# Two-layer attention trunk with memory attention, gated convolutional feed-forward and RMS norms

A Trainium2 kernel in Tile, and a series of changes to it. Each change is traced through the code, then its result is given.

The kernel keeps activations transposed in SBUF and splits the fp32 operands of its main products into a rounded high part and a low remainder, so that a product becomes several float32r matmuls accumulated in PSUM. Weights arrive as chunks through `stream`: `self.sp` loads them into seven `raw` buffers, `self.act` copies the high part and `self.dve` subtracts the low part into a three-deep ring. Side work such as norms, constants, memory loading and attention pairs runs as Python generators that `tick` advances while the main loop traces matmuls, two ticks for each 1024-column chunk in the attention projections. The `Ordered` wrapper chains every engine's instructions in the order in which they are traced, and Tile adds data dependencies and slot waits. A dry run first collects the list of weight chunks, and the second run emits the instructions.

## The inputs

The reference program's inputs, by name, type and shape:

~~~text
x: float32 [1, 256, 2048]
mem: float32 [1, 256, 2048]
positions: int32 [1, 256]
rel_bias: float32 [32, 32]
attn_norm: float32 [2, 2048]
mem_norm: float32 [2, 2048]
w_mem_kv: float32 [2, 2048, 1024]
ffn_norm: float32 [2, 2048]
ffn_w_up: float32 [2, 2048, 11264]
ffn_conv_w: float32 [2, 3, 11264]
ffn_conv_b: float32 [2, 11264]
ffn_w_down: float32 [2, 5632, 2048]
final_norm: float32 [2048]
sb_w_in: float32 [1, 2048, 6656]
sb_w_out: float32 [1, 2560, 2048]
fox_w_in: float32 [1, 2048, 6672]
fox_b_f: float32 [1, 16]
fox_w_out: float32 [1, 2560, 2048]
swa_w_in: float32 [0, 2048, 3072]
swa_sinks: float32 [0, 32]
swa_w_out: float32 [0, 2560, 2048]
mla_w_in: float32 [0, 2048, 1344]
mla_q_norm: float32 [0, 512]
mla_w_uq: float32 [0, 512, 3072]
mla_kv_norm: float32 [0, 256]
mla_w_ukv: float32 [0, 256, 4096]
mla_w_out: float32 [0, 2560, 2048]
~~~

## The kernel

This version passes the check below.

~~~python
from contextlib import ExitStack
import concourse.bass as bass
import concourse.tile as tile
from concourse import mybir
from concourse._compat import with_exitstack
F32 = mybir.dt.float32
F32R = mybir.dt.float32r
BF16 = mybir.dt.bfloat16
AF = mybir.ActivationFunctionType
ALU = mybir.AluOpType
AX = mybir.AxisListType
P = 128
T = 256
HD = 128
MH = 4
EPS = 1e-6
SCALE = HD ** -0.5
NEG = -1e30
CW = 1024
SPARE = 7
AHEAD = 2
SHIFT = 16
RAW = 7
def thirds(nf):
    a = (nf + 2) // 3
    b = (nf - a + 1) // 2
    return [a, b, nf - a - b]
class Nothing:
    def __getattr__(self, name):
        return self
    def __call__(self, *args, **kwargs):
        return self
    def __getitem__(self, key):
        return self
class Ordered:
    def __init__(self, tc, engine):
        self.tc, self.engine, self.last = tc, engine, None
    def __getattr__(self, name):
        op = getattr(self.engine, name)
        def issue(*args, **kwargs):
            r = op(*args, **kwargs)
            if self.last is not None:
                self.tc.add_manual_dep(r.ins, self.last,
                                       mybir.DependencyInfo(mybir.DependencyClass.NoSync,
                                                            mybir.DependencyReason.DATA), reason="order")
            self.last = r.ins.name
            return r
        return issue
class Late:
    def __init__(self, trunk, items, lo, hi):
        self.trunk, self.items, self.lo, self.hi = trunk, items, lo, hi
    def __len__(self):
        return self.hi - self.lo
    def __iter__(self):
        for i in range(self.lo, self.hi):
            self.trunk.need(self.items, i + 1)
            yield self.items[i]
class Trunk:
    def __init__(self, ctx, tc, a, out, chunks):
        self.a, self.out = a, out
        self.KT = a["xT"].shape[1]
        self.NH = a["wq0"].shape[0]
        self.NF = a["wg0"].shape[0]
        self.chunks, self.moving, self.dry = (*chunks, False) if chunks is not None else ([], set(), True)
        if self.dry:
            no = Nothing()
            self.sp = self.act = self.dve = self.pool = self.pe = no
            self.cp = self.rawp = self.wp = self.padp = self.bigp = self.slots = no
            self.pairp = self.vp = self.sm = self.rp = self.acc = self.zp = self.misc = no
        else:
            nc = tc.nc
            self.sp, self.act, self.dve, self.pool, self.pe = (
                Ordered(tc, e) for e in (nc.sync, nc.scalar, nc.vector, nc.gpsimd, nc.tensor))
            pool = lambda n, b, **k: ctx.enter_context(tc.tile_pool(name=n, bufs=b, **k))
            psum = dict(space=bass.MemoryType.PSUM)
            self.padp = pool("pad", 1)
            self.bigp = pool("big", 1)
            self.wp = pool("w", 1)
            self.slots = pool("slots", MH + max(self.NH, self.KT) + SPARE)
            self.vp = pool("v", 1)
            self.pairp = pool("pair", 3)
            self.rawp = pool("raw", RAW)
            self.cp = pool("const", 1)
            self.sm = pool("small", 2)
            self.rp = pool("rp", 2)
            self.acc = pool("acc", 4, **psum)
            self.zp = pool("zp", 1, **psum)
            self.misc = pool("misc", 2, **psum)
        self.n = 0
        self.bg = []
        self.chunk = self.loaded = self.copied = 0
        self.raws, self.ws, self.subs = {}, {}, []
    def nm(self, s):
        self.n += 1
        return f"{s}_{self.n}"
    def slot(self, dt=F32R, n=2 * T):
        return self.slots.tile([P, 2 * T], dt, tag="slot", name=self.nm("s"))[:, :n]
    def pair(self, dt=F32):
        return self.pairp.tile([P, 2, 384], dt, tag="pair", name=self.nm("p"))
    def small(self, tag, shape):
        return self.sm.tile(shape, F32, tag=tag, name=self.nm(tag))
    def acc_bank(self):
        return self.acc.tile([P, 2 * T], F32, tag="acc", name=self.nm("acc"))
    def misc_bank(self):
        return self.misc.tile([P, 2 * T], F32, tag="misc", name=self.nm("misc"))
    def pair_bank(self):
        return self.zp.tile([P, 2, 2 * T], F32, tag="zp", name=self.nm("zp"))
    def load(self, name, shape):
        t = self.cp.tile(shape, F32, tag=name, name=name)
        self.act.dma_start(t, self.a[name])
        return t
    def filled(self, name, value, n=P):
        t = self.cp.tile([P, n], F32, tag=name, name=name)
        self.pool.memset(t, value)
        return t
    def triangle(self, name, dt, op, inside, outside, cm, step, blocks=(0,)):
        n = (blocks[-1] + 1) * P
        t = self.slot(F32, n)
        self.pool.memset(t, inside)
        for b in blocks:
            d = t[:, b * P:(b + 1) * P]
            self.pool.affine_select(out=d, in_=d, compare_op=op, fill=outside, base=0, pattern=[[step, P]],
                                    channel_multiplier=cm)
        yield 1
        r = self.cp.tile([P, n], dt, tag=name, name=name)
        self.dve.tensor_copy(r, t)
        setattr(self, name, r)
    def consts(self):
        self.gains = self.load("gains", [P, 7, self.KT])
        self.mhalf = self.filled("mhalf", -0.5, 2)
        warm = self.small("ms", [P, 2])
        self.act.copy(warm, self.mhalf)
        self.ones = self.filled("ones", 1.0)
        self.ident = self.filled("ident", 0.0)
        self.pool.affine_select(out=self.ident, in_=self.ident, compare_op=ALU.not_equal, fill=1.0, base=0,
                                pattern=[[-1, P]], channel_multiplier=1)
    def late_consts(self):
        cp = self.cp
        self.identb = cp.tile([P, P], BF16, tag="identb", name="identb")
        self.dve.tensor_copy(self.identb, self.ident)
        self.negones = cp.tile([P, P], F32R, tag="negones", name="negones")
        self.dve.tensor_scalar(out=self.negones, in0=self.ones, scalar1=-1.0, scalar2=None, op0=ALU.mult)
        yield
        yield from self.triangle("negL", F32R, ALU.is_ge, -1.0, 0.0, 1, -1)
        yield
        yield from self.triangle("mcausal", BF16, ALU.is_ge, 0.0, NEG, 1, -1, (0, 1))
        yield
        yield from self.triangle("U", F32, ALU.is_ge, 1.0, 0.0, -1, 1)
        yield
        self.fsum = cp.tile([P, P], F32, tag="fsum", name="fsum")
        self.pool.memset(self.fsum, 0.0)
        for r in range(0, 6 * self.NH, self.NH):
            for i in range(2):
                d = self.fsum[:, r:r + self.NH]
                self.pool.affine_select(out=d, in_=d, compare_op=ALU.not_equal, fill=1.0, base=-i * self.NH,
                                        pattern=[[-1, self.NH]], channel_multiplier=1)
        yield 3
        heads, self.gate_rows = [], []
        for i, name in enumerate(("queries", "keys")):
            t = cp.tile([P, self.NH], F32, tag=name, name=name)
            self.pool.memset(t, 0.0)
            for b in (0, 32, 64):
                self.pool.affine_select(out=t, in_=t, compare_op=ALU.not_equal, fill=1.0, base=-b - i * self.NH,
                                        pattern=[[-1, self.NH]], channel_multiplier=1)
            heads.append(t)
        yield 2
        for t, name in zip(heads, ("in_queries", "in_keys")):
            r = cp.tile([P, 1], F32, tag=name, name=name)
            self.dve.tensor_reduce(out=r, in_=t, axis=AX.X, op=ALU.add)
            self.gate_rows.append(r)
        self.head_rows = cp.tile([P, self.NH], F32, tag="head_rows", name="head_rows")
        self.dve.tensor_tensor(out=self.head_rows, in0=heads[0], in1=heads[1], op=ALU.add)
        yield 20
        self.bf = self.load("bf", [P, P])
        self.cw = self.load("convw", [P, 2, 3, 2 * self.NF])
        self.cb = self.load("convb", [P, 2, 2 * self.NF])
    def spawn(self, gen, delay=-1):
        self.bg.append([0, gen])
        if delay < 0:
            self.step(self.bg[-1])
        else:
            self.bg[-1][0] = delay
    def step(self, job):
        try:
            job[0] += next(job[1]) or 0
        except StopIteration:
            self.bg.remove(job)
    def tick(self):
        for job in list(self.bg):
            if job[0] > 0:
                job[0] -= 1
            else:
                self.step(job)
        for sub in self.subs:
            sub()
        self.subs = []
    def need(self, res, n):
        while len(res) < n:
            self.tick()
    def drain(self):
        while self.bg:
            self.tick()
    def load_chunk(self, i, pieces=1):
        src = self.chunks[i]
        n = src.shape[-1]
        raw = self.rawp.tile([P, CW], F32, tag="raw", name=self.nm("raw"))[:, :n]
        for j in range(pieces):
            s = slice(j * n // pieces, (j + 1) * n // pieces)
            self.sp.dma_start(raw[:, s], src[:, s])
        self.raws[i] = raw
    def weight(self, name, i):
        return self.wp.tile([P, CW + (SHIFT if name == "wl" else 0)], F32R, tag=f"{name}{i % (AHEAD + 1)}",
                            name=self.nm(name))
    def shift(self, i):
        return 0 if i in self.moving else SHIFT
    def split_pieces(self, i, pieces):
        raw = self.raws.pop(i)
        n = raw.shape[-1]
        wh, wl = self.weight("wh", i)[:, :n], self.weight("wl", i)[:, self.shift(i):self.shift(i) + n]
        self.ws[i] = (wh, wl)
        for j in range(pieces):
            s = slice(j * n // pieces, (j + 1) * n // pieces)
            self.act.copy(wh[:, s], raw[:, s])
            yield lambda s=s: self.dve.tensor_tensor(out=wl[:, s], in0=raw[:, s], in1=wh[:, s].bitcast(F32),
                                                     op=ALU.subtract)
    def split_chunk(self, i):
        self.subs.extend(self.split_pieces(i, 1))
    def stream(self, src, moving=False):
        if self.dry:
            if moving:
                self.moving.add(len(self.chunks))
            self.chunks.append(src)
            return Nothing(), Nothing()
        i = self.chunk
        self.chunk += 1
        last = len(self.chunks)
        last_load = min(i + AHEAD + RAW, self.loaded + 2, last)
        while self.loaded < last_load:
            self.load_chunk(self.loaded)
            self.loaded += 1
        while self.copied < min(i + AHEAD + 1, last):
            self.split_chunk(self.copied)
            self.copied += 1
        return self.ws.pop(i)
    def mm(self, out, l, r, start=False, stop=False):
        self.pe.matmul(out, l, r, start=start, stop=stop, skip_group_check=True)
    def mm3(self, out, lh, ll, rh, rl, start, stop):
        self.mm(out, lh, rh, start, False)
        self.mm(out, lh, rl, False, False)
        self.mm(out, ll, rh, False, stop)
    def colmm(self, ps, w, c0, acts, start, stop):
        wh, wl = w
        for i, x in enumerate(acts):
            s = slice((c0 + i) * P, (c0 + i + 1) * P)
            last = stop and i == len(acts) - 1
            self.mm(ps, wh[:, s], x, start and i == 0, last)
            self.mm(ps[:, :T], wl[:, s], x[:, :T], False, last)
            if i % 4 == 3 or i == len(acts) - 1:
                self.tick()
    def col_job(self, src, acts):
        per = CW // P
        for c in range(0, len(acts), per):
            part = acts[c:c + per]
            w = self.stream(src[:, c * P:(c + len(part)) * P])
            if c == 0:
                ps = self.acc_bank()
            self.colmm(ps, w, 0, part, c == 0, c + per >= len(acts))
        return ps
    def row_job(self, src, acts, before=None):
        nch = src.shape[0]
        for c in range(nch):
            wh, wl = self.stream(src[c], True)
            if before:
                before(c + 2)
            if c == 0:
                pss = [self.acc_bank() for _ in range(2)]
            for i in range(2):
                x = acts[2 * c + i]
                s = slice(i * 512, (i + 1) * 512)
                first, last = c == i == 0, c == nch - 1 and i == 1
                if before:
                    for j, (at, w) in enumerate(((0, wh), (T, wh), (0, wl))):
                        for b in range(2):
                            self.mm(pss[b], x[:, at + b * P:at + (b + 1) * P], w[:, s], first and j == 0,
                                    last and j == 2)
                else:
                    for b in range(2):
                        self.mm3(pss[b], x[:, b * P:(b + 1) * P], x[:, T + b * P:T + (b + 1) * P],
                                 wh[:, s], wl[:, s], first, last)
                self.tick()
        return pss
    def high(self, dst, src):
        self.act.copy(dst, src)
    def low(self, dst, src, high):
        self.dve.tensor_tensor(out=dst, in0=src, in1=high.bitcast(F32), op=ALU.subtract)
    def gain_high(self, dst, x, g):
        self.act.activation(dst[:, :T], x, AF.Copy, scale=g)
    def gain_low(self, dst, x, g):
        self.dve.scalar_tensor_tensor(out=dst[:, T:], in0=x, scalar=g, in1=dst[:, :T].bitcast(F32),
                                      op0=ALU.mult, op1=ALU.subtract)
    def new_ssq(self):
        return [self.rp.tile([P, T], F32, tag="ssq", name=self.nm("ssq"), bufs=1)]
    def square(self, ssq, x, k):
        sq = ssq[0] if k == 0 else self.slot(F32, T)
        self.act.activation(sq, x, AF.Square)
        return sq
    def add_square(self, ssq, sq, k):
        if k > 0:
            self.pool.tensor_tensor(out=ssq[0], in0=ssq[0], in1=sq, op=ALU.add)
        if k == self.KT - 1:
            ssq.append(None)
    def row_norm(self, name, out, lead):
        n = self.KT * P // 512
        part = self.small("part", [P, 2, n])
        row = self.bigp.tile([P, n, 512], F32, tag="memv", name=self.nm("row"))
        raws = [row[:, q] for q in range(n)]
        raws += [self.bigp.tile([P, 512], F32, tag=f"memk{q}", name=self.nm("row")) for q in range(n)]
        for j in range(2 * n + lead):
            if j < 2 * n:
                self.sp.dma_start(raws[j], self.a[name][j // n][:, j % n * 512:(j % n + 1) * 512])
            if j >= lead:
                i = j - lead
                self.act.activation(raws[i], raws[i], AF.Square, accum_out=part[:, i // n, i % n:i % n + 1])
            yield
        total, ms, rcol = (self.small(t, [P, 2]) for t in ("total", "ms", "rcol"))
        self.dve.tensor_reduce(out=total, in_=part, axis=AX.X, op=ALU.add)
        self.dve.tensor_scalar(out=ms, in0=total, scalar1=1.0 / (self.KT * P), scalar2=EPS, op0=ALU.mult, op1=ALU.add)
        self.pool.tensor_tensor(out=rcol, in0=ms, in1=self.mhalf, op=ALU.pow)
        yield 1
        out.append(rcol)
    def rnorm(self, ssq, res, scaled=False, rcol=None):
        if rcol is None:
            while len(ssq) < 2:
                yield
            yield 1
            ps = self.misc_bank()
            for b in range(2):
                self.mm(ps[:, b:b + 1], ssq[0][:, b * P:(b + 1) * P], self.ones[:, 0:1], b == 0, True)
            yield
            ms = self.small("ms", [P, 2])
            self.dve.tensor_scalar(out=ms, in0=ps[:, 0:2], scalar1=1.0 / (self.KT * P), scalar2=EPS,
                                   op0=ALU.mult, op1=ALU.add)
            rcol = [self.small("rcol", [P, 2])]
            self.pool.tensor_tensor(out=rcol[0], in0=ms, in1=self.mhalf, op=ALU.pow)
            yield
        while not rcol:
            yield
        rcol = rcol[0]
        res.append(rcol)
        yield
        ps = self.misc_bank()
        for b in range(2):
            self.mm(ps[:, b * P:(b + 1) * P], rcol[:, b:b + 1].to_broadcast([P, P]), self.ident, b == 0, True)
        yield
        rB = self.rp.tile([P, T], F32, tag="rB", name=self.nm("rB"))
        self.act.copy(rB, ps[:, :T])
        res.append(rB)
        if scaled:
            rBs = self.rp.tile([P, T], F32, tag="rBs", name=self.nm("rBs"), bufs=1)
            self.dve.tensor_scalar(out=rBs, in0=rB, scalar1=SCALE, scalar2=None, op0=ALU.mult)
            res.append(rBs)
    def halves(self, ps, rB):
        t = self.slot(F32, T)
        self.act.copy(t, ps[:, T:])
        self.dve.tensor_tensor(out=t, in0=ps[:, :T], in1=t, op=ALU.add)
        self.dve.tensor_tensor(out=t, in0=t, in1=rB, op=ALU.mult)
        return t
    def scaled_split(self, dst, ps, res, i):
        while len(res) <= i:
            yield
        t = self.halves(ps, res[i])
        yield
        self.high(dst[:, :T], t)
        yield
        self.low(dst[:, T:], t, dst[:, :T])
    def row_split(self, dst, pss, res):
        while not res:
            yield
        rcol = res[0]
        for b in range(2):
            s = rcol[:, b:b + 1]
            self.act.activation(dst[:, b, 0], pss[b], AF.Copy, scale=s)
            yield
            self.dve.scalar_tensor_tensor(out=dst[:, b, 1], in0=pss[b], scalar=s, in1=dst[:, b, 0].bitcast(F32),
                                          op0=ALU.mult, op1=ALU.subtract)
    def tri_values(self, v, hs, a_h, a_l, os_):
        ps = self.misc_bank()
        for i in range(2):
            q = ps[:, i * T:(i + 1) * T]
            h, l = a_h[:, i], a_l[:, i]
            self.mm3(q, v[:, 0, 0, hs[i]], v[:, 0, 1, hs[i]], h[:, :T], l[:, :T], i == 0, True)
            self.mm3(q[:, P:], v[:, 1, 0, hs[i]], v[:, 1, 1, hs[i]], h[:, T:], l[:, T:], False, True)
        yield from self.outputs(ps, os_)
    def outputs(self, ps, os_):
        yield
        for i, o in enumerate(os_):
            self.high(o[:, :T], ps[:, i * T:(i + 1) * T])
        yield
        for i, o in enumerate(os_):
            self.low(o[:, T:], ps[:, i * T:(i + 1) * T], o[:, :T])
    def strict(self, t):
        for b in (0, 2):
            d = t[:, :, b * P:(b + 1) * P]
            self.pool.affine_select(out=d, in_=d, compare_op=ALU.is_gt, fill=0.0, base=0,
                                    pattern=[[0, 2], [1, P]], channel_multiplier=-1)
    def sb_pair(self, qs, ks, v, hs, os_):
        z = self.pair_bank()
        for i in range(2):
            q, k = qs[i], ks[i]
            self.mm3(z[:, i, :T], k[:, :P], k[:, T:T + P], q[:, :T], q[:, T:], True, True)
            self.mm3(z[:, i, T:384], k[:, P:T], k[:, T + P:], q[:, P:T], q[:, T + P:], False, True)
        zz = z[:, :, :384]
        yield
        sp = self.pair()
        self.act.activation(sp, zz, AF.Abs)
        yield
        self.act.activation(sp, sp, AF.Exp, scale=-1.0)
        yield
        self.act.activation(sp, sp, AF.Ln, bias=1.0)
        yield
        self.dve.scalar_tensor_tensor(out=sp, in0=zz, scalar=0.0, in1=sp, op0=ALU.max, op1=ALU.add)
        yield
        self.strict(sp)
        yield
        sh, sl = self.pair(F32R), self.pair(F32R)
        self.high(sh, sp)
        yield
        self.low(sl, sp, sh)
        yield 1
        for i in range(2):
            for s in (sh[:, i], sl[:, i]):
                self.mm(z[:, i, :384], self.negL, s, stop=True)
                self.mm(z[:, i, P:T], self.negones, s[:, T:], stop=True)
        yield
        w = self.pair()
        self.act.activation(w, zz, AF.Exp)
        yield
        self.strict(w)
        yield
        ah, al = self.pair(F32R), self.pair(F32R)
        self.high(ah, w)
        yield
        self.low(al, w, ah)
        yield
        yield from self.tri_values(v, hs, ah, al, os_)
    def softmax(self, s, w, parts):
        n = len(parts)
        nmx, den, rec = (self.small(t, [P, 4]) for t in ("nmx", "den", "rec"))
        for i, (h, c) in enumerate(parts):
            self.dve.tensor_reduce(out=nmx[:, i:i + 1], in_=s[:, h, c], axis=AX.X, op=ALU.max, negate=True)
        yield
        for i, (h, c) in enumerate(parts):
            self.act.activation(w[h][:, c], s[:, h, c], AF.Exp, bias=nmx[:, i:i + 1], accum_out=den[:, i:i + 1])
        yield
        self.dve.reciprocal(rec[:, :n], den[:, :n])
        for i, (h, c) in enumerate(parts):
            self.dve.tensor_scalar(out=w[h][:, c], in0=w[h][:, c], scalar1=rec[:, i:i + 1], scalar2=None,
                                   op0=ALU.mult)
        yield 1
    def fox_gates(self, xg, res):
        KT, NH = self.KT, self.NH
        n = KT * NH
        raw = self.slot(F32, n).rearrange("p (k h) -> p k h", h=NH)
        self.sp.dma_start(raw, self.a["wf"])
        while len(res) < 3:
            yield
        rcol = res[0]
        W = 2 * NH
        wfs = []
        for k in range(0, KT, 4):
            wf = self.slot()
            parts = wf.rearrange("p (k r a h) -> p k r a h", k=4, a=2, h=NH)
            src = raw[:, k:k + 4].unsqueeze(2).to_broadcast([P, 4, P // W, NH])
            self.high(parts[:, :, :, 0], src)
            yield
            self.low(parts[:, :, :, 1], src, parts[:, :, :, 0])
            wfs.append(wf)
        yield
        ps = self.misc_bank()
        for k in range(KT):
            self.mm(ps, wfs[k // 4][:, k % 4 * P:(k % 4 + 1) * P], xg[k], k == 0, k == KT - 1)
            if k % 4 == 3:
                yield
        fall = self.slot(F32)
        self.act.copy(fall, ps)
        yield
        ps = self.misc_bank()
        for b in range(2):
            for i in range(2):
                self.mm(ps[:, b * P:(b + 1) * P], fall[:, i * T + b * P:i * T + (b + 1) * P], self.fsum,
                        b == i == 0, i == 1)
        yield
        f, e, low = (self.slot(F32, T).rearrange("p (b r) -> p b r", b=2) for _ in range(3))
        for b in range(2):
            self.dve.scalar_tensor_tensor(out=f[:, b], in0=ps[:, b * P:(b + 1) * P], scalar=rcol[:, b:b + 1],
                                          in1=self.bf, op0=ALU.mult, op1=ALU.add)
        yield
        self.act.activation(e, f, AF.Abs)
        self.act.activation(e, e, AF.Exp, scale=-1.0)
        yield
        self.act.activation(e, e, AF.Ln, bias=1.0)
        self.dve.scalar_tensor_tensor(out=low, in0=f, scalar=0.0, in1=f, op0=ALU.max, op1=ALU.subtract)
        yield
        self.dve.tensor_tensor(out=e, in0=e, in1=low, op=ALU.add)
        yield 2
        ps = self.misc_bank()
        self.mm(ps[:, :P], e[:, 0], self.U, True, True)
        self.mm(ps[:, P:T], e[:, 0], self.ones, False, False)
        self.mm(ps[:, P:T], e[:, 1], self.U, False, True)
        yield
        c, rest = self.slot(F32, T), self.slot(F32, T)
        self.act.copy(c, ps[:, :T])
        yield
        hi, mid = self.slot(BF16, T), self.slot(BF16, T)
        c3 = self.slot(BF16, T)
        self.dve.tensor_copy(hi, c)
        self.dve.tensor_tensor(out=rest, in0=c, in1=hi, op=ALU.subtract)
        self.dve.tensor_copy(mid, rest)
        yield
        self.dve.tensor_tensor(out=c3, in0=rest, in1=mid, op=ALU.subtract)
        self.dve.tensor_copy(c3[0:32], hi[0:32])
        self.dve.tensor_copy(c3[32:64], mid[32:64])
        yield
        queries, keys = self.gate_rows
        neg = self.small("neg", [P, 1])
        self.dve.tensor_scalar(out=neg, in0=queries, scalar1=-1.0, scalar2=None, op0=ALU.mult)
        ck, cq = (self.cp.tile([P, T], BF16, tag=n, name=n) for n in ("ck", "cq"))
        self.dve.tensor_scalar(out=ck, in0=c3, scalar1=keys[:, 0:1], scalar2=queries[:, 0:1],
                               op0=ALU.mult, op1=ALU.add)
        self.dve.tensor_scalar(out=cq, in0=c3, scalar1=neg[:, 0:1], scalar2=keys[:, 0:1],
                               op0=ALU.mult, op1=ALU.add)
        self.gates = [ck, cq]
    def fox_pair(self, qs, ks, v, hs, os_, h0):
        while not self.gates:
            yield
        ck, cq = self.gates
        ch = self.slot(BF16).rearrange("p (i q) -> p i q", i=2)
        for i in range(2):
            self.dve.tensor_scalar(out=ch[:, i], in0=cq, scalar1=self.head_rows[:, h0 + i:h0 + i + 1], scalar2=None,
                                   op0=ALU.mult)
        yield
        s = self.pair_bank()
        q0, q1, d = slice(0, P), slice(P, T), slice(T, 384)
        for i in range(2):
            q, k, z = qs[i], ks[i], s[:, i]
            self.mm3(z[:, :T], q[:, q1], q[:, T + P:], k[:, :T], k[:, T:], True, True)
            self.mm3(z[:, d], q[:, q0], q[:, T:T + P], k[:, q0], k[:, T:T + P], False, True)
            self.mm(z[:, :T], ch[:, i, q1], ck, stop=True)
            self.mm(z[:, d], ch[:, i, q0], ck[:, q0], stop=True)
            self.mm(z[:, P:384], self.identb, self.mcausal, stop=True)
        yield
        w = self.pair()
        yield from self.softmax(s, [w[:, i] for i in range(2)],
                                [(i, c) for i in range(2) for c in (slice(0, T), d)])
        pt = self.pair_bank()
        for i in range(2):
            for dst, src in ((0, 2), (1, 0), (2, 1)):
                self.pe.transpose(pt[:, i, dst * P:(dst + 1) * P], w[:, i, src * P:(src + 1) * P], self.ident)
        yield
        ph, pl = self.pair(F32R), self.pair(F32R)
        self.high(ph, pt[:, :, :384])
        yield
        self.low(pl, pt[:, :, :384], ph)
        yield
        yield from self.tri_values(v, hs, ph, pl, os_)
    def mem_pair(self, qs, h0, os_):
        s = self.pair_bank()
        for i in range(2):
            q, k = qs[i], self.memk[h0 + i]
            for b in range(2):
                self.mm3(s[:, i, b * T:(b + 1) * T], q[:, b * P:(b + 1) * P], q[:, T + b * P:T + (b + 1) * P],
                         k[:, :T], k[:, T:], b == 0, True)
        yield
        w = [self.slot(F32) for _ in range(2)]
        yield from self.softmax(s, w, [(i, slice(b * T, (b + 1) * T)) for i in range(2) for b in range(2)])
        pt = self.pair_bank()
        for i in range(2):
            for m in range(2):
                for b in range(2):
                    self.pe.transpose(pt[:, i, m * T + b * P:m * T + (b + 1) * P],
                                      w[i][:, b * T + m * P:b * T + (m + 1) * P], self.ident)
        yield
        ph, pl = [self.slot() for _ in range(2)], [self.slot() for _ in range(2)]
        for i in range(2):
            self.high(ph[i], pt[:, i])
        yield
        for i in range(2):
            self.low(pl[i], pt[:, i], ph[i])
        yield
        ps = self.misc_bank()
        for i in range(2):
            hs = slice((h0 + i) * HD, (h0 + i + 1) * HD)
            for m in range(2):
                mt = slice(m * T, (m + 1) * T)
                self.mm3(ps[:, i * T:(i + 1) * T], self.memv[:, m, 0, hs], self.memv[:, m, 1, hs],
                         ph[i][:, mt], pl[i][:, mt], i == m == 0, m == 1)
        yield from self.outputs(ps, os_)
    def then(self, gen, done, items):
        yield from gen
        done.extend(items)
    def mem_load(self, l, xm):
        KT = self.KT
        raws = {}
        for k in range(0, KT + 4, 2):
            if k < KT:
                raws[k] = self.slot(F32)
                self.sp.dma_start(raws[k], self.a["memT"][:, k:k + 2, :].rearrange("p a t -> p (a t)"))
            if k < 4:
                yield 3
                continue
            for j in range(2):
                m = k - 4 + j
                src = raws[k - 4][:, j * T:(j + 1) * T]
                g = self.gains[:, 2 + l, m:m + 1]
                t = self.slot()
                self.gain_high(t, src, g)
                yield
                self.gain_low(t, src, g)
                xm.append(t)
            if l == 0:
                yield
    def mem_norm(self, rcol):
        res = []
        yield from self.rnorm(None, res, False, rcol)
        self.mrcol = self.cp.tile([P, 2], F32, tag="mrcol", name="mrcol")
        self.mrB = self.cp.tile([P, T], F32, tag="mrB", name="mrB")
        yield
        self.dve.tensor_copy(self.mrcol, res[0])
        self.dve.tensor_copy(self.mrB, res[1])
        self.mres.extend([self.mrcol, self.mrB])
    def mem_kv(self, l, xm):
        a = self.a
        self.need(xm, self.KT)
        self.memk = []
        for h in range(MH):
            ps = self.col_job(a[f"wmk{l}"][h], xm)
            t = self.bigp.tile([P, 2 * T], F32R, tag=f"memk{h}", name=self.nm("memk"))
            self.spawn(self.scaled_split(t, ps, self.mres, 1))
            self.memk.append(t)
        pss = self.row_job(a[f"wmv{l}"], xm)
        self.memv = self.bigp.tile([P, 2, 2, 512], F32R, tag="memv", name=self.nm("memv"))
        self.spawn(self.row_split(self.memv, pss, self.mres))
    def mixer(self, l, ssq, before=None):
        a, xg = self.a, self.xg
        os_, om, xm, res = [], [], [], []
        if before:
            xcol, mcol = [], []
            self.spawn(self.rnorm(None, res, True, xcol), 15)
            self.spawn(self.row_norm("xR", xcol, 8), 0)
            self.spawn(self.row_norm("memR", mcol, 13), 18)
            self.spawn(self.mem_norm(mcol), 30)
            self.spawn(self.late_consts(), 3)
        else:
            self.spawn(self.rnorm(ssq, res, True), 2)
        self.spawn(self.mem_load(l, xm), 12 if before else 3)
        if l == 1:
            self.spawn(self.fox_gates(xg, res), 0)
        for g in range(self.NH // 4):
            pss = self.row_job(a[f"wv{l}"][g], xg, before if g == 0 else None)
            v = self.vp.tile([P, 2, 2, 512], F32R, tag="v", name=self.nm("v"))
            self.spawn(self.row_split(v, pss, res))
            for p in range(2):
                qs, ks, hs, oo = [], [], [], []
                for i in range(2):
                    h = 4 * g + 2 * p + i
                    for name, dst, r in (("wq", qs, 2), ("wk", ks, 1)):
                        ps = self.col_job(a[f"{name}{l}"][h], xg)
                        dst.append(self.slot())
                        self.spawn(self.scaled_split(dst[-1], ps, res, r))
                    hs.append(slice((2 * p + i) * HD, (2 * p + i + 1) * HD))
                    oo.append(self.slot())
                os_.extend(oo)
                if l == 0:
                    self.spawn(self.sb_pair(qs, ks, v, hs, oo), 2)
                else:
                    self.spawn(self.fox_pair(qs, ks, v, hs, oo, 4 * g + 2 * p), 1)
            if g == 0:
                self.mem_kv(l, xm)
        for p in range(MH // 2):
            qs, oo = [], []
            for i in range(2):
                ps = self.col_job(a[f"wqm{l}"][2 * p + i], xg)
                qs.append(self.slot())
                self.spawn(self.scaled_split(qs[-1], ps, res, 2))
                oo.append(self.slot())
            self.spawn(self.then(self.mem_pair(qs, 2 * p, oo), om, oo), 4 if p else 5)
        return os_, om
    def project(self, parts, done):
        for n0 in range(0, self.KT, 4):
            pss = []
            for i, (src, per, acts) in enumerate(parts):
                last = i == len(parts) - 1
                for j in range(0, 4, per):
                    w = self.stream(src(n0 + j))
                    for m in range(per):
                        if i == 0:
                            pss.append(self.acc_bank())
                        self.colmm(pss[j + m], w, m * len(acts), acts, i == 0, last)
                        if last:
                            self.spawn(self.add_to_x(n0 + j + m, pss[j + m], done))
    def add_to_x(self, n, ps, done):
        x = self.x[:, n]
        for half in (ps[:, T:], ps[:, :T]):
            self.dve.tensor_tensor(out=x, in0=half, in1=x, op=ALU.add)
        if done:
            yield
            yield from done(n)
    def next_norm(self, g):
        ssq = self.new_ssq()
        def done(n):
            x, gain = self.x[:, n], self.gains[:, g, n:n + 1]
            self.gain_high(self.xg[n], x, gain)
            sq = self.square(ssq, x, n)
            yield
            self.gain_low(self.xg[n], x, gain)
            self.add_square(ssq, sq, n)
        return ssq, done
    def to_rows(self):
        n = self.KT * P // 512
        self.xr = [pool.tile([P, n, 512], F32, tag=tag, name=f"xr{tag}")
                   for pool, tag in ((self.bigp, "memv"), (self.vp, "v"))]
        self.gain_rows = []
        for g in range(n):
            t = self.bigp.tile([P, 512], F32, tag=f"memk{g}", name=f"gr{g}")
            self.sp.dma_start(t, self.a["gainR"][:, g * 512:(g + 1) * 512])
            self.gain_rows.append(t)
        for k in range(0, self.KT, 2):
            ps = self.misc_bank()
            for b in range(2):
                for j in range(2):
                    self.pe.transpose(ps[:, (2 * b + j) * P:(2 * b + j + 1) * P], self.x[:, k + j, b * P:(b + 1) * P],
                                      self.ident)
            yield
            for b in range(2):
                self.act.copy(self.xr[b][:, k // 4, k % 4 * P:(k % 4 + 2) * P], ps[:, b * T:(b + 1) * T])
            yield 1
    def project_rows(self, src, n, hid, lo, last):
        nch, ng = (n + 1) // 2, self.KT * P // 512
        if last:
            self.final_start()
        for g in range(ng):
            pss = None
            held = AHEAD + 1 if last and g == ng - 1 else 1
            for c0 in [*range(nch - held), nch - held]:
                ws = []
                for c in range(c0, nch if c0 == nch - held else c0 + 1):
                    w = self.stream(src[g][:, c * CW:min((c + 1) * CW, n * 512)], True)
                    ws.extend((w, c, i) for i in range(min(2, n - 2 * c)))
                if pss is None:
                    pss = [self.acc_bank() for _ in range(2)]
                steps = [((b,), t) for b in range(2) for t in ws] if len(ws) > 2 else [((0, 1), t) for t in ws]
                for bs, ((wh, wl), c, i) in steps:
                    self.need(hid, lo + 2 * c + i + 1)
                    x, s = hid[lo + 2 * c + i], slice(i * 512, (i + 1) * 512)
                    end = 2 * c + i == n - 1
                    for b in bs:
                        self.mm3(pss[b], x[:, b * P:(b + 1) * P], x[:, T + b * P:T + (b + 1) * P],
                                 wh[:, s], wl[:, s], c == i == 0, end)
                    if len(bs) > 1 or i:
                        self.tick()
                    if end:
                        for b in bs:
                            self.spawn(self.add_to_rows(b, g, pss[b], last))
    def add_to_rows(self, b, g, ps, last):
        x = self.xr[b][:, g]
        self.dve.tensor_tensor(out=x, in0=ps, in1=x, op=ALU.add)
        if not last:
            return
        if g < 3:
            yield
        self.act.activation(self.slot(F32), x, AF.Square, accum_out=self.parts[b][:, g:g + 1])
        y = self.y[:, b, g * 512:(g + 1) * 512]
        self.dve.tensor_tensor(out=y, in0=x, in1=self.gain_rows[g], op=ALU.mult)
        if g == self.KT * P // 512 - 1:
            self.finish(b)
        return
        yield
    def final_start(self):
        n = self.KT * P // 512
        self.y = self.x.rearrange("p (b k) t -> p b (k t)", b=2)
        self.parts = [self.small(f"part{b}", [P, n]) for b in range(2)]
    def finish(self, b):
        total, ms, r = (self.small(f"{t}{b}", [P, 1]) for t in ("total", "ms", "r"))
        self.dve.tensor_reduce(out=total, in_=self.parts[b], axis=AX.X, op=ALU.add)
        self.dve.tensor_scalar(out=ms, in0=total, scalar1=1.0 / (self.KT * P), scalar2=EPS, op0=ALU.mult, op1=ALU.add)
        self.pool.tensor_tensor(out=r, in0=ms, in1=self.mhalf[:, 0:1], op=ALU.pow)
        for g, dma in ((2, self.act), (0, self.sp), (1, self.act), (3, self.sp)):
            y = self.y[:, b, g * 512:(g + 1) * 512]
            if g == 2:
                self.act.activation(y, y, AF.Copy, scale=r)
            else:
                self.dve.tensor_scalar(out=y, in0=y, scalar1=r, scalar2=None, op0=ALU.mult)
            dma.dma_start(self.out[b][:, g * 512:(g + 1) * 512], y)
    def conv(self, ps, rn, l, j):
        while len(rn) < 2:
            yield
        u = self.halves(ps, rn[1])
        yield
        w = lambda t: self.cw[:, l, t, j:j + 1]
        c = self.slot(F32, T)
        self.act.activation(c, u, AF.Identity, scale=w(2), bias=self.cb[:, l, j:j + 1])
        yield
        for d in (1, 2):
            self.dve.scalar_tensor_tensor(out=c[:, d:], in0=u[:, :T - d], scalar=w(2 - d), in1=c[:, d:],
                                          op0=ALU.mult, op1=ALU.add)
        yield
        return c
    def gate(self, ps, rn, l, j, out):
        s = yield from self.conv(ps, rn, l, j)
        self.act.activation(s, s, AF.Silu)
        out.append(s)
    def value(self, ps, rn, l, j, gate, hid):
        c = yield from self.conv(ps, rn, l, self.NF + j)
        while not gate:
            yield
        self.dve.tensor_tensor(out=c, in0=c, in1=gate[0], op=ALU.mult)
        yield
        h = self.slot()
        self.high(h[:, :T], c)
        yield
        self.low(h[:, T:], c, h[:, :T])
        hid.append(h)
    def ffn(self, l, ssq):
        a = self.a
        rn, hid = [], []
        self.spawn(self.rnorm(ssq, rn), 2)
        if l == 1:
            self.spawn(self.to_rows(), 10)
        lo = up = 0
        for t, n in enumerate(thirds(self.NF)):
            while up < min(lo + n + 2, self.NF):
                g = []
                self.spawn(self.gate(self.col_job(a[f"wg{l}"][up], self.xg), rn, l, up, g))
                self.spawn(self.value(self.col_job(a[f"wu{l}"][up], self.xg), rn, l, up, g, hid))
                up += 1
            if l == 1:
                self.project_rows(a[f"wd1{t}"], n, hid, lo, t == 2)
                lo += n
                continue
            c = min((n + 1) // 2, CW // P)
            src = a[f"wd{l}{t}"]
            done = None
            if t == 2:
                ssq, done = self.next_norm(1)
            first, rest = Late(self, hid, lo, lo + c), Late(self, hid, lo + c, lo + n)
            self.project([(lambda m: src[m][:, :c * P], 1, first), (lambda m: src[m][:, c * P:], 1, rest)], done)
            lo += n
        return ssq
    def start(self):
        KT = self.KT
        def fetch(p):
            if 2 * p < KT:
                self.sp.dma_start(self.x[:, 2 * p:2 * p + 2], self.a["xT"][:, 2 * p:2 * p + 2])
        def prepare(p, piece=None):
            for k in (2 * p, 2 * p + 1) if 2 * p < KT else ():
                x, g = self.x[:, k], self.gains[:, 0, k:k + 1]
                self.gain_high(self.xg[k], x, g)
                low = next(piece) if piece else None
                self.gain_low(self.xg[k], x, g)
                if piece:
                    low()
        if not self.dry:
            for c in range(5):
                fetch(c)
                self.load_chunk(c, 2 if c == 0 else 1)
            for p in range(5, KT // 2):
                fetch(p)
        for c in range(2):
            prepare(c, None if self.dry else self.split_pieces(c, 2))
        self.loaded, self.copied = 5, 2
        return [], prepare
    def place(self):
        self.blank(self.padp, "pad", 1920)
        for i in range(AHEAD + 1):
            for name in ("wh", "wl"):
                t = self.weight(name, i)
                if not self.dry:
                    self.pool.memset(t[:, :1].bitcast(F32), 0.0)
            self.blank(self.wp, f"gap{i}", 512 - 4 * SHIFT)
    def blank(self, pool, tag, size):
        if not self.dry:
            t = pool.tile([P, size // 4], F32, tag=tag, name=tag)
            self.pool.memset(t[:, :1], 0.0)
    def run(self):
        KT = self.KT
        self.place()
        xg = self.bigp.tile([P, KT, 2 * T], F32R, tag="xg", name="xg")
        self.x = self.bigp.tile([P, KT, T], F32, tag="x", name="x")
        self.xg = [xg[:, k] for k in range(KT)]
        self.gates, self.mres = [], []
        self.consts()
        ssq, before = self.start()
        half = min(8, self.NH)
        for l in range(2):
            os_, om = self.mixer(l, ssq, before if l == 0 else None)
            ssq, done = self.next_norm(4 + l)
            wo, wom = self.a[f"wo{l}"], self.a[f"wom{l}"]
            parts = [(lambda n: wo[n][:, :half * P], 1, os_[:half])]
            if self.NH > half:
                parts.append((lambda n: wo[n][:, half * P:], 1, os_[half:]))
            parts.append((lambda n: wom[n // 2], 2, Late(self, om, 0, MH)))
            self.project(parts, done)
            ssq = self.ffn(l, ssq)
        self.drain()
@with_exitstack
def trunk_kernel(ctx, tc, arrays, out):
    order = Trunk(ctx, tc, arrays, out, None)
    order.run()
    Trunk(ctx, tc, arrays, out, (order.chunks, order.moving)).run()
def pack(i):
    import numpy as np
    f = {k: np.asarray(v) for k, v in i.items()}
    D = f["x"].shape[-1]
    KT = D // P
    NH = D // HD
    FF = f["ffn_w_down"].shape[1]
    NF = FF // P
    MW = MH * HD
    def cols(w):
        K, N = w.shape
        return np.ascontiguousarray(w.reshape(K // P, P, N // P, P).transpose(2, 1, 0, 3)).reshape(N // P, P, K)
    def rows(w):
        K, N = w.shape
        t = w.reshape(K // (2 * P), 2, P, N // 512, 512).transpose(3, 0, 2, 1, 4)
        return np.ascontiguousarray(t).reshape(N // 512, K // (2 * P), P, 1024)
    def act(x):
        return np.ascontiguousarray(x[0].T.reshape(KT, P, T).transpose(1, 0, 2))
    def vec(g):
        return g.reshape(g.shape[:-1] + (-1, P))
    o = {"xT": act(f["x"]), "memT": act(f["mem"])}
    for n in ("x", "mem"):
        o[f"{n}R"] = np.ascontiguousarray(f[n][0].reshape(2, P, D))
    g = np.concatenate([f["attn_norm"], f["mem_norm"], f["ffn_norm"], f["final_norm"][None]])
    o["gainR"] = np.ascontiguousarray(np.broadcast_to(f["final_norm"], (P, D)))
    o["gains"] = np.ascontiguousarray(vec(g).transpose(2, 0, 1))
    o["convw"] = np.ascontiguousarray(vec(f["ffn_conv_w"]).transpose(3, 0, 1, 2))
    o["convb"] = np.ascontiguousarray(vec(f["ffn_conv_b"]).transpose(2, 0, 1))
    bf = np.zeros((P, P), np.float32)
    for r in range(0, 6 * NH, NH):
        bf[:, r:r + NH] = f["fox_b_f"]
    o["bf"] = bf
    fox = f["fox_w_in"][0]
    o["wf"] = np.ascontiguousarray(fox[:, 3 * D:3 * D + NH].reshape(KT, P, NH).transpose(1, 0, 2))
    for l, (w, wo, qm) in enumerate(((f["sb_w_in"][0], f["sb_w_out"][0], 3 * D),
                                     (fox, f["fox_w_out"][0], 3 * D + NH))):
        o[f"wq{l}"] = cols(w[:, :D])
        o[f"wk{l}"] = cols(w[:, D:2 * D])
        o[f"wv{l}"] = rows(w[:, 2 * D:3 * D])
        o[f"wqm{l}"] = cols(w[:, qm:qm + MW])
        kv = f["w_mem_kv"][l]
        o[f"wmk{l}"] = cols(kv[:, :MW])
        o[f"wmv{l}"] = rows(kv[:, MW:])[0]
        o[f"wo{l}"] = cols(wo[:D])
        m = cols(wo[D:])
        o[f"wom{l}"] = np.ascontiguousarray(m.reshape(KT // 2, 2, P, MW).transpose(0, 2, 1, 3)).reshape(KT // 2, P, 2 * MW)
        up = f["ffn_w_up"][l]
        o[f"wg{l}"] = cols(up[:, :FF])
        o[f"wu{l}"] = cols(up[:, FF:])
        lo = 0
        for t, n in enumerate(thirds(NF)):
            w = f["ffn_w_down"][l][lo * P:(lo + n) * P]
            o[f"wd{l}{t}"] = cols(w) if l == 0 else np.ascontiguousarray(
                w.reshape(n, P, D // 512, 512).transpose(2, 1, 0, 3)).reshape(D // 512, P, n * 512)
            lo += n
    return o
def kernel(**inputs):
    import numpy as np
    import concourse.bacc as bacc
    from concourse.bass_utils import run_bass_kernel_spmd
    arrays = pack(inputs)
    nc = bacc.Bacc("TRN2", target_bir_lowering=False, num_devices=1)
    aps = {k: nc.dram_tensor(f"in_{k}", v.shape, mybir.dt.from_np(v.dtype), kind="ExternalInput").ap()
           for k, v in arrays.items()}
    shape = (2, P, arrays["gainR"].shape[1])
    out = nc.dram_tensor("out_y", shape, F32, kind="ExternalOutput").ap()
    with tile.TileContext(nc) as tc:
        trunk_kernel(tc, aps, out)
    r = run_bass_kernel_spmd(nc, [{f"in_{k}": v for k, v in arrays.items()}], core_ids=[0])
    y = r.results[0]["out_y"]
    return y.reshape(1, T, -1)
~~~

## The check

Each version is built for the chip and then run in the instruction-level simulator with its race detector on. The run must end, and the outputs must be finite and agree with the reference within bounds. A version can fail by a data race (a PSUM bank conflict among them), a semaphore race, a deadlock, NaN or inf, wrong values, a read of memory that it has not written, or a refusal by the build. The simulator fills memory that was never written with NaN and refuses most reads of bytes that still belong to an earlier tile. Tile gives a tile its slot at its first write; tiles of one tag take their slots in the order in which the code first writes them, while other ready work may be reordered; a deadlock over slots is found when the kernel is built.

## Change 1, to the kernel above

~~~diff
--- before.py
+++ after.py
@@ -312,8 +312,7 @@
     def row_norm(self, name, out, lead):
         n = self.KT * P // 512
         part = self.small("part", [P, 2, n])
-        row = self.bigp.tile([P, n, 512], F32, tag="memv", name=self.nm("row"))
-        raws = [row[:, q] for q in range(n)]
+        raws = [self.bigp.tile([P, n, 512], F32, tag="memv", name=self.nm("row"))[:, q] for q in range(n)]
         raws += [self.bigp.tile([P, 512], F32, tag=f"memk{q}", name=self.nm("row")) for q in range(n)]
         for j in range(2 * n + lead):
             if j < 2 * n:
@@ -647,8 +646,8 @@
             xcol, mcol = [], []
             self.spawn(self.rnorm(None, res, True, xcol), 15)
             self.spawn(self.row_norm("xR", xcol, 8), 0)
-            self.spawn(self.row_norm("memR", mcol, 13), 18)
-            self.spawn(self.mem_norm(mcol), 30)
+            self.spawn(self.row_norm("memR", mcol, 13), 24)
+            self.spawn(self.mem_norm(mcol), 36)
             self.spawn(self.late_consts(), 3)
         else:
             self.spawn(self.rnorm(ssq, res, True), 2)
~~~

The change gives each of the first `n` row pieces in `row_norm` its own full-size tile of tag `memv`, and starts the `memR` `row_norm` and `mem_norm` six ticks later. Two things are to be checked: whether each `memv` tile's `Square` can run before the next one's DMA needs the single buffer, and whether `mres` fills before `mem_kv` needs an `acc` bank back.

Tag `memv` has one buffer. A row tile takes it at its DMA and returns it after its `Square`, `lead` ticks later. For `xR` the first `Square` is traced at tick 9, behind weight copies up to chunk 6, whose DMAs precede every row DMA on `self.sp`; the later pieces follow likewise and that loop drains. For `memR`, delay 24 puts the DMA of piece 0 at tick 25, that of piece 1 at tick 26, and the first `Square` at tick 38.

`mem_load` traces the DMA of `raws[8]` at tick 27 and its `gain_high` at tick 33. Piece 1's DMA waits for the buffer of piece 0; piece 0 waits for its `Square`; `self.act` holds that `Square` behind the `gain_high`; the `gain_high` needs the `raws[8]` DMA; `self.sp` holds that DMA behind piece 1's. The circle is closed.

`mres` is extended at tick 51, and the first `mem_kv` column job ends at tick 52 with four `acc` banks, so the second place holds. The build deadlocks on `memv`.

Verdict: it deadlocks.

Result: the version deadlocked.

~~~text
DeadlockException: Deadlock detected!
Tile row_97_612 (needed by I-633, InstDMACopy from kernel.py::41) is waiting for a slot of tag 'memv' of pool 'big' (bufs=1); all of that tag's slots are held by row_96_611.
If the tiles on a line above must be live at the same time, raise bufs= for their tag or give some of them another tag.
  line 975, in kernel: with tile.TileContext(nc) as tc:
~~~

## Change 2, to the kernel above

~~~diff
--- before.py
+++ after.py
@@ -312,9 +312,7 @@
     def row_norm(self, name, out, lead):
         n = self.KT * P // 512
         part = self.small("part", [P, 2, n])
-        row = self.bigp.tile([P, n, 512], F32, tag="memv", name=self.nm("row"))
-        raws = [row[:, q] for q in range(n)]
-        raws += [self.bigp.tile([P, 512], F32, tag=f"memk{q}", name=self.nm("row")) for q in range(n)]
+        raws = [self.slot(F32) for q in range(2 * n)]
         for j in range(2 * n + lead):
             if j < 2 * n:
                 self.sp.dma_start(raws[j], self.a[name][j // n][:, j % n * 512:(j % n + 1) * 512])
~~~

The change has `row_norm` load its `2 * n` row pieces into tiles of tag `slot` instead of `memv` and `memk` tiles. Two things are to be checked: whether the `slots` pool can hold these pieces beside the `xm`, `raws` and `triangle` tiles without a circular wait, and whether DMAs that `self.sp` orders behind a row DMA are never needed to free that row's slot.

`finish` writes four 512-column pieces, so `n` is 4, `KT` and `NH` are 16, and `slots` holds 4 + 16 + 7 = 27 buffers. The `xR` rows are written at ticks 1 to 8 and squared at ticks 9 to 16, beside one `triangle` tile at a time. The `memR` rows are written at ticks 19 to 26 and squared from tick 32. At tick 31 eight rows, eight `xm` tiles, three `raws` and three query or key tiles make 22. At tick 33 six rows, nine `xm`, three `raws`, four query or key tiles and one `halves` tile make 23, the peak while rows are live, so four buffers stay free.

On `self.act` the first `memR` `Square` does stand behind `gain_high` on `raws[4]` and `raws[6]`, whose DMAs at ticks 21 and 24 follow row DMAs on `self.sp`. No row DMA needs that `Square`, because every piece finds its own buffer. Each wait therefore points to an instruction traced earlier, and no circle can form.

Verdict: it passes the check.

Result: the version passed the check.

## Change 3, to the kernel above

~~~diff
--- before.py
+++ after.py
@@ -649,7 +649,7 @@
             self.spawn(self.row_norm("xR", xcol, 8), 0)
             self.spawn(self.row_norm("memR", mcol, 13), 18)
             self.spawn(self.mem_norm(mcol), 30)
-            self.spawn(self.late_consts(), 3)
+            self.spawn(self.late_consts(), 4)
         else:
             self.spawn(self.rnorm(ssq, res, True), 2)
         self.spawn(self.mem_load(l, xm), 12 if before else 3)
@@ -741,7 +741,7 @@
         for g in range(ng):
             pss = None
             held = AHEAD + 1 if last and g == ng - 1 else 1
-            for c0 in [*range(nch - held), nch - held]:
+            for c0 in range(nch - held + 1):
                 ws = []
                 for c in range(c0, nch if c0 == nch - held else c0 + 1):
                     w = self.stream(src[g][:, c * CW:min((c + 1) * CW, n * 512)], True)
~~~

The change starts `late_consts` one tick later and rewrites the chunk list in `project_rows` as a single `range(nch - held + 1)`. Two things are to be checked: whether the new range yields the same `c0` values for every `nch` and `held` that occur, and whether the tiles `late_consts` makes still take their slots and get written in time for `sb_pair` and the later users.

`[*range(nch - held), nch - held]` and `range(nch - held + 1)` list the same numbers whenever `nch - held` is not negative. With `held` at 1, `nch` is at least 1. With `held` at `AHEAD + 1` = 3, a negative difference would make the starting kernel slice `src[g]` from a negative column to at most 0 and hand the matmuls an empty chunk, so `nch` is at least 3 there. The last element is still `nch - held`, which is what the inner `range` tests.

`late_consts` first steps at tick 5. Its `triangle` tiles live at ticks 6 to 8, 9 to 11 and 12 to 14, one at a time in a 27-buffer tag that otherwise holds only `raws[0]` from tick 13. `negones` is written at tick 5 and `negL` at tick 8, while the first `sb_pair` multiplies by them at tick 44. `cw` and `cb` load at tick 43; `conv` reads them only after the layer 0 mixer, which lasts over 190 ticks. `U`, `fsum`, `mcausal` and `bf` serve layer 1.

Verdict: it passes the check.

Result: the version passed the check.

## Change 4, on top of change 2

~~~diff
--- before.py
+++ after.py
@@ -647,7 +647,7 @@
             self.spawn(self.row_norm("xR", xcol, 8), 0)
             self.spawn(self.row_norm("memR", mcol, 13), 18)
             self.spawn(self.mem_norm(mcol), 30)
-            self.spawn(self.late_consts(), 3)
+            self.spawn(self.late_consts(), 17)
         else:
             self.spawn(self.rnorm(ssq, res, True), 2)
         self.spawn(self.mem_load(l, xm), 12 if before else 3)
~~~

The change raises the starting delay of `late_consts` from 3 ticks to 17. Two things are to be checked: whether the `triangle` tiles of tag `slot` can get buffers and be released among the `row_norm` and `mem_load` tiles live at that time, and whether `negL`, `negones` and the other constants are set before `sb_pair` and their later users are traced.

With delay 17 `late_consts` first steps at tick 18. Its three `triangle` tiles live at ticks 19 to 21, 22 to 24 and 25 to 27, and each is read once by `self.dve.tensor_copy` before the next is set. At tick 27 the 27-buffer `slot` tag holds eight `memR` rows, five `xm` tiles, three `raws` and two query or key tiles, 18 in all, and a `triangle` tile makes 19. The peak of 23 while rows are live is reached at tick 33, when all three are released. Every first write thus finds a buffer without waiting for an access traced later. The makers, `self.pool` and `self.dve`, stand behind work that needs `xR` rows, memory tiles and weight chunks, all of it traced earlier.

`negones` is written at tick 18 and `negL` is set at tick 21. The first `sb_pair` starts at tick 35 and reaches its `self.negL` matmuls at tick 44. `fsum` follows at tick 28, `gate_rows` and `head_rows` at tick 35, and `bf`, `cw` and `cb` at tick 56. Their users are the layer 0 feed-forward and layer 1, behind a mixer of over 190 ticks.

Verdict: it passes the check.

Result: the version passed the check.

## Change 5, on top of change 2

~~~diff
--- before.py
+++ after.py
@@ -312,7 +312,8 @@
     def row_norm(self, name, out, lead):
         n = self.KT * P // 512
         part = self.small("part", [P, 2, n])
-        raws = [self.slot(F32) for q in range(2 * n)]
+        raws = [self.bigp.tile([P, n, 512], F32, tag="memv", name=self.nm("row"))[:, q] for q in range(n)]
+        raws += [self.bigp.tile([P, 512], F32, tag=f"memk{q}", name=self.nm("row")) for q in range(n)]
         for j in range(2 * n + lead):
             if j < 2 * n:
                 self.sp.dma_start(raws[j], self.a[name][j // n][:, j % n * 512:(j % n + 1) * 512])
~~~

The change moves the row pieces of `row_norm` from `slot` tiles back to `bigp`, with a separate full-size `memv` tile for each of the first `n` pieces. Two things are to be checked: whether each `memv` tile can be released before the next is first written, given `lead` and the order on `self.sp`, and whether the `memk` and `memv` tiles of `mem_kv` follow the row tiles safely.

`bigp` has `bufs=1`, so the first four row tiles share one `memv` buffer, returned only after each `Square`. In the `xR` loop the first `Square` comes at tick 9, behind weight copies up to chunk 6, all loaded ahead of the rows, and the loop drains. In the `memR` loop, delay 18 and `lead` 13 put piece 0's DMA at tick 19, piece 1's at tick 20 and the first `Square` at tick 32.

`mem_load` traces the DMA of `raws[4]` at tick 21 and `gain_high` on it at tick 27. Piece 1's DMA waits for the buffer held by piece 0. Piece 0 is released by its `Square`, which `self.act` keeps behind that `gain_high`. The `gain_high` waits for the `raws[4]` DMA, which `self.sp` keeps behind piece 1's DMA. The one `memv` buffer can never pass from piece 0 to piece 1.

The `mem_kv` tiles are written after tick 52, while the last row `Square` is traced at tick 39, so their order is right; the build deadlocks before it matters.

Verdict: it deadlocks.

Result: the version deadlocked.

~~~text
DeadlockException: Deadlock detected!
Tile row_73_502 (needed by I-519, InstDMACopy from kernel.py::41) is waiting for a slot of tag 'memv' of pool 'big' (bufs=1); all of that tag's slots are held by row_72_501.
If the tiles on a line above must be live at the same time, raise bufs= for their tag or give some of them another tag.
  line 975, in kernel: with tile.TileContext(nc) as tc:
~~~

## Change 6, on top of change 4

~~~diff
--- before.py
+++ after.py
@@ -312,7 +312,8 @@
     def row_norm(self, name, out, lead):
         n = self.KT * P // 512
         part = self.small("part", [P, 2, n])
-        raws = [self.slot(F32) for q in range(2 * n)]
+        raws = [self.bigp.tile([P, n, 512], F32, tag="memv", name=self.nm("row"))[:, q] for q in range(n)]
+        raws += [self.bigp.tile([P, 512], F32, tag=f"memk{q}", name=self.nm("row")) for q in range(n)]
         for j in range(2 * n + lead):
             if j < 2 * n:
                 self.sp.dma_start(raws[j], self.a[name][j // n][:, j % n * 512:(j % n + 1) * 512])
~~~

The change puts the row pieces of `row_norm` back in `bigp`, each of the first `n` in its own full-size `memv` tile, while `late_consts` keeps its delay of 17. Two things are to be checked: whether the single `memv` buffer is freed by each `Square` before the next row DMA must issue, and whether the `triangle` tiles get their slots and finish before `sb_pair` needs `negL`.

Each of the first four row pieces needs the single `memv` buffer from its DMA until its `Square`. The `xR` pieces pass, since their `Square` instructions at ticks 9 to 12 follow weight copies and `gain_high` instructions whose DMAs lie ahead of the waiting row DMA on `self.sp`. The `memR` pieces 0 and 1 are loaded at ticks 19 and 20, and the first `Square` is traced at tick 32.

Between them `mem_load` puts the DMA of `raws[4]` on `self.sp` at tick 21 and its `gain_high` on `self.act` at tick 27. So piece 1's DMA waits for piece 0's `Square`, that `Square` stands behind the `gain_high`, the `gain_high` needs the `raws[4]` DMA, and this DMA stands behind piece 1's. With one buffer the wait is circular.

`late_consts` starts at tick 18 and uses only `self.pool` and `self.dve` until its loads at tick 56, so it neither breaks nor causes the circle. Its `triangle` tiles find free `slot` buffers, and `negL` is set at tick 21, before `sb_pair` reads it at tick 44. The deadlock on `memv` remains.

Verdict: it deadlocks.

Result: the version deadlocked.

~~~text
DeadlockException: Deadlock detected!
Tile row_70_422 (needed by I-442, InstDMACopy from kernel.py::41) is waiting for a slot of tag 'memv' of pool 'big' (bufs=1); all of that tag's slots are held by row_69_421.
If the tiles on a line above must be live at the same time, raise bufs= for their tag or give some of them another tag.
  line 975, in kernel: with tile.TileContext(nc) as tc:
~~~
